# A change to a kernel

A Trainium2 kernel in raw Bass. Each change is traced through the code before it is run; then its result is given, and at the end why.

## The inputs

From the reference program:

~~~python
D_MODEL = 1024
BATCH = 1
SEQ = 512
DEPTH = 2
DEC_BATCH = 8
DEC_SEQ = 8
PAST_LEN = 1024
PAGE_SIZE = 128
N_MIXERS = 2
N_ATTN_LAYERS = (DEPTH + 1) // 2
N_RWKV_LAYERS = DEPTH // 2
HEAD_DIM = 64
N_HEADS = D_MODEL // HEAD_DIM
N_KV_HEADS = 4
GROUP = N_HEADS // N_KV_HEADS
WINDOW = 128
BLOCK = WINDOW
N_BUCKETS = 32
MAX_DISTANCE = 128
RWKV_HEAD = 64
RWKV_HEADS = D_MODEL // RWKV_HEAD
LORA_DECAY = 64
LORA_AAA = 64
LORA_MV = 32
LORA_GATE = 160
GN_EPS = 64e-5
D_FF = -(-8 * D_MODEL // (3 * 256)) * 256
ALPHA = (2 * DEPTH) ** 0.25
BETA = (8 * DEPTH) ** -0.25
LN_EPS = 1e-5
kernel_name = 'hybrid_swa_sink_rwkv7_deepnorm_step'
~~~

The reference program's inputs, by name, type and shape:

~~~text
x_prompt: float32 [1, 512, 1024]
x_sample: float32 [8, 8, 1024]
cache_win_k: float32 [1, 8, 128, 4, 64]
cache_win_v: float32 [1, 8, 128, 4, 64]
state_shift: float32 [1, 8, 1024]
state_wkv: float32 [1, 8, 16, 64, 64]
rel_bias: float32 [32, 16]
ln_g: float32 [2, 2, 1024]
ln_b: float32 [2, 2, 1024]
attn_w_qkv: float32 [1, 1024, 1536]
attn_b_qkv: float32 [1, 1536]
attn_w_o: float32 [1, 1024, 1024]
attn_b_o: float32 [1, 1024]
attn_sinks: float32 [1, 16]
rwkv_mix: float32 [1, 6, 1024]
rwkv_w_rkv: float32 [1, 3, 1024, 1024]
rwkv_w0: float32 [1, 1024]
rwkv_w1: float32 [1, 1024, 64]
rwkv_w2: float32 [1, 64, 1024]
rwkv_a0: float32 [1, 1024]
rwkv_a1: float32 [1, 1024, 64]
rwkv_a2: float32 [1, 64, 1024]
rwkv_v0: float32 [0, 1024]
rwkv_v1: float32 [0, 1024, 32]
rwkv_v2: float32 [0, 32, 1024]
rwkv_g1: float32 [1, 1024, 160]
rwkv_g2: float32 [1, 160, 1024]
rwkv_k_k: float32 [1, 1024]
rwkv_k_a: float32 [1, 1024]
rwkv_r_k: float32 [1, 16, 64]
rwkv_ln_w: float32 [1, 1024]
rwkv_ln_b: float32 [1, 1024]
rwkv_w_o: float32 [1, 1024, 1024]
ffn_w_gu: float32 [2, 1024, 5632]
ffn_w_down: float32 [2, 2816, 1024]
~~~

## The kernel

This version passes the check below. Parts that the changes do not touch are left out, as marked.

~~~python
from contextlib import ExitStack
import numpy as np
import concourse.bass as bass
from concourse import mybir
from concourse.alu_op_type import AluOpType as ALU
F32 = mybir.dt.float32
F32R = mybir.dt.float32r
ACT = mybir.ActivationFunctionType
AX_X = mybir.AxisListType.X
P = 128
D = 1024
KB = D // P
SEQ = 512
DB, DT = 8, 8
NS = DB * DT
T = SEQ + NS
TH = T // 2
HEADS = 16
KV = 4
GROUP = HEADS // KV
HD = 64
WIN = 128
# ... lines 23 to 28 left out
CH = 64
NCH = SEQ // CH
PADP = NCH * (CH + 1)
PADT = PADP + DB * (DT + 1)
NPAIR = HEADS // 2
LEVELS = 6
# ... lines 35 to 77 left out
    for level in range(LEVELS):
# ... lines 79 to 97 left out
def build_program(nc, ins, outs, scratch):
    cols, width = constant_layout()
    ctx = ExitStack()
    with ctx:
        def sb(name, shape, dt=F32):
            return ctx.enter_context(nc.sbuf_tensor(name, shape, dt))
        def sem(name):
            return ctx.enter_context(nc.semaphore(name))
        def region(*tensors):
            with ExitStack() as scope:
                return [scope.enter_context(nc.sbuf_tensor(n, s, d)) for n, s, d in tensors]
        cst = sb("cst", [P, width])
        def const(name):
            lo, hi = cols[name]
            return cst[:, lo:hi]
# ... lines 113 to 119 left out
        dense = [("x", [P, KB, T], F32), ("raw", [P, 2, KMAX, P], F32), ("wh", [P, 2, KMAX, P], F32R),
                 ("wl", [P, 2, KMAX, P], F32R), ("xh", [P, KB, T], F32R), ("xl", [P, KB, T], F32R),
                 ("lnw", [P, 5, T], F32)]
        NP2 = NPAIR // 2
        wkv1 = [("kk", [P, KB, T], F32), ("bb", [P, KB, T], F32), ("cc", [P, KB, PADT], F32),
                ("zr0", [P, NPAIR, 2, CH], F32), ("zbd0", [P, NPAIR, 2, CH], F32), ("bbd", [P, NPAIR, 2, CH], F32),
                ("kbd", [P, NPAIR, 2, CH], F32), ("vbd", [P, NPAIR, 2, CH], F32),
                ("btm", [P, NPAIR, P], F32), ("ktm", [P, NPAIR, P], F32), ("vtm", [P, NPAIR, P], F32),
                ("vtc", [P, NPAIR, CH], F32), ("lzb", [P, NPAIR, 2, CH], F32), ("lzk", [P, NPAIR, 2, CH], F32),
                ("pc0", [P, NPAIR, DB], F32), ("pc1", [P, NPAIR, DB], F32)]
        kk, bb, cc, zr0, zbd0, bbd, kbd, vbd, btm, ktm, vtm, vtc, lzb, lzk, pc0, pc1 = region(*wkv1)
# ... lines 131 to 135 left out
        xnat, prow, relb, onehot, toep_sb = region(("xnat", [P, 5, D], F32), ("prow", [P, D], F32),
                                           ("relb", [P, HEADS], F32), ("onehot", [NBUCKET + 1, TOEP], F32), ("toep_sb", [HEADS, TOEP], F32))
        (qkvT, biasT, bias_s, S, PT, vtok, ktok, kvnew, ck, cv, ckT, qs, stat) = region(
            ("qkvT", [P, QB, T], F32), ("biasT", [P, HEADS, 2 * WIN], F32), ("bias_s", [P, KEYS], F32),
# ... lines 140 to 142 left out
        hh, hl = region(("hh", [P, FB, T], F32R), ("hl", [P, FB, T], F32R))
        gbuf, hbuf = lnw[:, 0:2, :], lnw[:, 2:4, :]
        yout, = region(("yout", [P, 5, D], F32))
        rr, kx, vv = [ctx.enter_context(nc.sbuf_tensor(n, s, F32)) for n, s in (
            ("rr", [P, KB, T]), ("kx", [P, KB, T]), ("vv", [P, KB, T]))]
        xx, mf, mt, twa, wa2, shc, sho, sg, reset = region(
            ("xx", [P, KB, T], F32), ("mf", [P, 2, T], F32), ("mt", [P, 2, T], F32), ("twa", [P, T], F32),
            ("wa2", [P, D], F32), ("shc", [P, KB, 9], F32), ("sho", [9, D], F32),
            ("sg", [P, 2, T], F32), ("reset", [P, PADT], F32))
        g2a, g2b, sg_back, f_rk, f_dev, f_sq, f_sd, f_bon, f_gt = region(
            ("g2a", [P, D], F32), ("g2b", [L_GATE - P, D], F32), ("sg_back", [P, 2, T], F32), ("f_rk", [P, 2, T], F32), ("f_dev", [P, 3, T], F32),
            ("f_sq", [P, 2, T], F32), ("f_sd", [P, 2, T], F32), ("f_bon", [P, 3, T], F32), ("f_gt", [P, 2, T], F32))
# ... lines 155 to 172 stand in the diff
        def bkm(p, which):
            return cc[:, 2 * (p % 2) + which, 0:DB * HD]
        ps = ctx.enter_context(nc.psum_tensor("ps", [P, 8, 512], F32))
        halves = [(0, 0), (1, TH)]
        top, low = slice(0, HD), slice(HD, P)
        def two(ap):
            return ap.rearrange("p a (h n) -> p (a h) n", h=2)
        def acc(a):
            return ps[:, 2 * a:2 * a + 2, 0:TH]
        def col(row, j):
# ... lines 183 to 217 left out
        def ev(name):
            if name not in sems:
                sems[name] = sem(name)
            return sems[name]
# ... lines 222 to 227 left out
        def _(sp):
# ... lines 229 to 303 left out
            for p in range(NPAIR):
                if p >= 4:
                    sp.wait_ge(ev("s0_mm"), p - 3)
                for h, part in ((0, top), (1, low)):
                    for q in range(2):
                        sp.dma_start(cc[part, 2 * (p % 4) + q, 0:4 * P].rearrange("p (b x) -> p b x", b=4)[:, :, h * HD:(h + 1) * HD],
                                     ins["state_wkv"][0, 4 * q:4 * q + 4, 2 * p + h].rearrange("b v k -> v b k")).then_inc(ev(f"n0_in{p % 4}"), 16)
            sp.wait_ge(ev("state_kept"), STATE_STORES)
            square(PH["ro"], ins["rwkv_w_o"][0], x_back=True)
            ffn(PH["gu1"], PH["dn1"], 1)
        @block.gpsimd
        def _(pool):
            nc.gpsimd.memset(prow[:], 0.0).then_inc(ev("row_zero"), 1)
# ... lines 317 to 322 stand in the diff
                        pool.wait_ge(hi_done, 2 * i + (ph.n0 + s + 1))
                        nc.gpsimd.tensor_tensor(wl[:, s, 0:ph.kb, :], raw[:, s, 0:ph.kb, :],
                                                wh[:, s, 0:ph.kb, :].bitcast(F32), ALU.subtract).then_inc(raw_free, 1)
            for name in ("qkv", "wo", "gu0", "dn0", "r", "k", "v"):
# ... lines 327 to 343 stand in the diff
            def level_masks(c, levels):
                pool.wait_ge(ev("c_kv"), c + 1)
                for level in range(levels):
                    for g in range(2):
# ... lines 348 to 365 stand in the diff
            level_masks(NCH, 3)
            for t in range(KB + 1):
                if t < KB:
                    pool.wait_ge(ev("affine"), t + 1)
                    nc.gpsimd.tensor_tensor(f_dev[:, t % 3, :], f_dev[:, t % 3, :], f_bon[:, t % 3, :], ALU.add
                                            ).then_inc(ev("bonused"), 1)
                if t >= 1:
                    pool.wait_ge(op_hi, KB * OP["z"] + t)
                    nc.gpsimd.tensor_tensor(xl[:, t - 1, :], f_dev[:, (t - 1) % 3, :], xh[:, t - 1, :].bitcast(F32), ALU.subtract
                                            ).then_inc(op_ready, 1)
# ... lines 376 to 378 left out
        def _(pe):
            mm = nc.tensor.matmul
            ident = const("ident")
            def slab(a, s, kb, high, low_, k0, first, last):
                for k in range(kb):
                    for w, o in ((wh, high), (wh, low_), (wl, high)):
                        for b, t0 in halves:
                            out = mm(ps[:, 2 * a + b, 0:TH], w[:, s, k, :], o[:, k0 + k, t0:t0 + TH],
                                     start=(first and k == 0 and w is wh and o is high),
# ... lines 388 to 553 left out
            lora_in(1, [(lambda k: a1s[:, k, :], low, 4)])
# ... lines 555 to 558 left out
            lora_in(2, [(lambda k: g1s[:, k, 0:P], slice(0, P), 4), (lambda k: g1s[:, k, P:L_GATE], slice(0, L_GATE - P), 6)])
            pe.wait_ge(ev("proj_taken"), 1)
            pe.wait_ge(acc_free, PH["v"].m1 + 2)
            for i_l, part in enumerate((top, low)):
                for j in range(KB):
# ... lines 564 to 567 left out
                    mm(ps[:, b, :], wa2[part, j * P:(j + 1) * P], twa[part, 0:SEQ], start=True, stop=True)
                    mm(ps[:, b + 1, 0:NS], wa2[part, j * P:(j + 1) * P], twa[part, SEQ:T], start=True, stop=True).then_inc(ev("lora2_mm"), 1)
            for j in range(KB):
# ... lines 571 to 573 left out
                for b, t0 in halves:
                    out = mm(ps[:, 4 + 2 * (j % 2) + b, 0:TH], const("bdones"), ef2[:, j % 2, t0:t0 + TH], start=True, stop=True)
                out.then_inc(ev("kk_sum"), 1)
            pairs = [range(g * NP2, (g + 1) * NP2) for g in range(2)]
            def flat(ap):
                return ap.rearrange("p h t -> p (h t)")
            def gram_b(n, q):
                pe.wait_ge(ev("c_pre"), n + 1)
                for g in range(2):
                    for n_, p in enumerate(pairs[g]):
                        out = mm(ps[:, g, n_ * P:(n_ + 1) * P], flat(bbd[:, p]), flat(zr[q][:, p]), start=True, stop=True)
                    out.then_inc(ev("gb"), 1)
            def gram_k(n, q):
                pe.wait_ge(ev("c_kv"), n + 1)
                for g in range(2):
                    for n_, p in enumerate(pairs[g]):
                        out = mm(ps[:, 2 + g, n_ * P:(n_ + 1) * P], flat(kbd[:, p]), flat(zr[q][:, p]), start=True, stop=True)
                    out.then_inc(ev("gk"), 1)
            def token_major(n, first=False):
                for src, bank, name in ((vbd, 0, "tv"), (bbd, 4, "tb"), (kbd, 6, "tk")):
                    if name == "tb" and not first:
                        pe.wait_ge(ev("sadd"), 2 * n)
                    for g in range(2):
                        if name == "tv":
                            pe.wait_ge(ev("gram_b"), 2 * n + (g + 1))
                        for n_, p in enumerate(pairs[g]):
                            out = nc.tensor.transpose(ps[:, bank + g, n_ * P:(n_ + 1) * P], flat(src[:, p]), ident)
                        out.then_inc(ev(name), 1)
# ... lines 602 to 624 stand in the diff
                            if level < levels - 1:
# ... lines 626 to 637 stand in the diff
                            mm(o, flat(sbd[:, p]), const("ident2"), start=True, stop=False)
                        else:
# ... lines 640 to 652 stand in the diff
                for g in range(2):
                    pe.wait_ge(ev("sac"), 2 * c + (g + 1))
                    for n_, p in enumerate(pairs[g]):
                        o = ps[:, 4 + g, n_ * CH:(n_ + 1) * CH]
                        if not sample:
                            mm(o, flat(sbd[:, p]), zr[q][:, p, 1, :], start=True, stop=False)
                        mm(o, flat(sabd[:, p]), lrb[q][:, p, :], start=sample, stop=False)
                        out = mm(o, vtm[:, p, :], lrk[q][:, p, :], start=False, stop=True)
                    out.then_inc(ev("o"), 1)
                if sample:
                    return
                for g in range(2):
                    for n_, p in enumerate(pairs[g]):
                        o = ps[:, 6 + g, 256 + n_ * HD:256 + (n_ + 1) * HD]
                        mm(o, btm[:, p, :], sac[:, p, :], start=True, stop=False)
                        out = mm(o, ktm[:, p, :], vtc[:, p, :], start=False, stop=True)
                    out.then_inc(ev("st"), 1)
            def step(c, q, transposes=True):
                invert(c, LEVELS)
                state_step(c, q, LEVELS, ahead_b=lambda: gram_b(c + 1, 1 - q), ahead_k=lambda: gram_k(c + 1, 1 - q))
                if transposes:
                    token_major(c + 1)
            pe.wait_ge(ev("wkv_zero"), 1)
            gram_b(0, 0)
            gram_k(0, 0)
            token_major(0, first=True)
            with nc.tensor.Fori(0, NCH // 2 - 1) as i:
                for q in range(2):
                    step(2 * i + q, q)
            step(NCH - 2, 0)
            step(NCH - 1, 1, transposes=False)
            pe.wait_ge(ev("hats"), 1)
# ... lines 685 to 691 stand in the diff
            pe.wait_ge(ev("tok_b"), 2 * NCH + 2)
            pe.wait_ge(ev("tok_k"), 2 * NCH + 2)
            pe.wait_ge(ev("state_out"), 1)
            for t in range(NPAIR + 1):
                if t < NPAIR:
                    pe.wait_ge(ev(f"n0_in{t % 4}"), 64 * (t // 4 + 1))
                    if t >= 2:
                        pe.wait_ge(ev("s0bd"), t - 1)
                    for b in range(DB):
                        out = nc.tensor.transpose(ps[:, 4 + 2 * (t % 2) + b // 4, (b % 4) * P:(b % 4 + 1) * P], n0(t, b), ident)
                    out.then_inc(ev("s0_mm"), 1)
                if t >= 1:
# ... lines 704 to 707 left out
                    for b in range(DB):
                        at = b * 2 * DT
                        out = mm(ps[:, p % 2, at:at + 2 * DT].rearrange("p (z t) -> p z t", z=2),
# ... lines 711 to 715 left out
                    for b in range(DB):
                        out = mm(ps[:, 2 + p % 2, b * HD:(b + 1) * HD], s0bd[p % 2][:, b, :], dpc[:, b, :], start=True, stop=True)
                    out.then_inc(ev("sp_mm"), 1)
            pe.wait_ge(ev("zs_taken"), NPAIR)
            invert(NCH, 3)
            state_step(NCH, 0, 3, sample=True)
            for p in range(NPAIR):
# ... lines 723 to 726 left out
                mm(o, sabd[:, p].rearrange("p h v -> p (h v)"), bkm(p, 0), start=True, stop=False)
                mm(o, vtm[:, p, :], bkm(p, 1), start=False, stop=True).then_inc(ev("sst_mm"), 1)
            pe.wait_ge(ev("g2_in"), 64)
            for t in range(KB + 1):
                if t < KB:
# ... lines 732 to 734 left out
                    for src, bank in ((f_rk[:, t % 2], 0), (kk[:, t], 2)):
                        for b, t0 in halves:
                            out = mm(ps[:, bank + b, 0:TH], const("bdones"), src[:, t0:t0 + TH], start=True, stop=True)
# ... lines 738 to 756 left out
            for t in range(5):
                n_ = P if t < 4 else NS
# ... lines 759 to 767 left out
        def _(act):
# ... lines 769 to 793 left out
            def ffn(i_ffn):
                up = PH[f"gu{i_ffn}"]
                def body(i, last):
                    for q in range(2):
# ... lines 798 to 804 left out
                        A(hh[:, bass.ds(2 * i + q, 1), :], hbuf[:, q:q + 1, :], ACT.Copy).then_inc(hid_hi, 1)
# ... lines 806 to 816 left out
            def norm(i_ln, ph, gain, shift_row):
# ... lines 818 to 823 left out
                A(lnw[:, 1, :], lnw[:, 1, :], ACT.Sqrt, bias=const("eps")[:, 0:1]).then_inc(ev("ln_sd"), 1)
                for j in range(KB):
                    act.wait_ge(ev("ln_hat"), KB * i_ln + j + 1)
                    A(x[:, j, :], x[:, j, :], ACT.Identity, bias=col(shift_row, j), scale=col(gain, j)).then_inc(ev("ln_x"), 1)
                    if i_ln in (0, 2):
                        act.wait_ge(ev("ln_x"), KB * i_ln + j + 1)
                        A(xh[:, j, :], x[:, j, :], ACT.Copy).then_inc(op_hi, 1)
            for j in range(KB):
                act.wait_ge(ev("xT"), j + 1)
                A(x[:, j, 0:SEQ], ps[:, j % 4, :], ACT.Copy).then_inc(ev("xT_taken"), 1)
            act.wait_ge(ev("xT"), KB + 1)
            A(x[:, :, SEQ:T], ps[:, 4, :].rearrange("p (k n) -> p k n", k=KB), ACT.Copy).then_inc(ev("xT_taken"), 1)
# ... lines 836 to 838 left out
            for j in range(KB):
                A(xh[:, j, :], x[:, j, :], ACT.Copy).then_inc(op_hi, 1)
# ... lines 841 to 862 left out
            A(vtok[:, 2:4, :], ps[:, 7, :].rearrange("p (a n) -> p a n", a=2), ACT.Copy).then_inc(ev("tok_taken"), 1)
            act.wait_ge(ev("tok_taken"), 1)
            act.dma_start(outs["pk"].rearrange("a b w h d -> w (a b) (h d)"), ktok[:].unsqueeze(1)).then_inc(ev("kv_kept"), 16)
# ... lines 866 to 872 left out
            for t in range(U + 1):
# ... lines 874 to 880 left out
                if t >= 1:
                    u = t - 1
                    n_ = 1 if u < KV else 2
# ... lines 884 to 886 left out
                    A(PT[:, u % 2, 0:n_ * 512].rearrange("p (a n) -> p a n", a=n_), ps[:, 4:4 + n_, :], ACT.Copy).then_inc(ev("pt_taken"), 1)
# ... lines 888 to 916 left out
            act.dma_start(wa2[top, :], ins["rwkv_w2"][0]).then_inc(ev("lora_w_in"), 16)
            act.dma_start(wa2[low, :], ins["rwkv_a2"][0]).then_inc(ev("lora_w_in"), 16)
            def mixed_high(step):
                for j in range(KB):
                    act.wait_ge(ev("mt"), KB * step + j + 1)
                    A(xh[:, j, :], mt[:, j % 2, :], ACT.Copy).then_inc(op_hi, 1)
            def take_into(dst):
                def take(blk, s):
                    A(two(dst[:, bass.ds(blk, 1), :]), acc(s), ACT.Copy).then_inc(acc_free, 1)
# ... lines 926 to 928 left out
            A(sho[:].rearrange("p (a n) -> p a n", a=2), ps[0:9, 6:8, :], ACT.Copy).then_inc(ev("sh_taken"), 1)
# ... lines 930 to 935 left out
            A(twa[top].rearrange("p (h n) -> p h n", h=2), ps[top, 4:6, 0:TH], ACT.Tanh).then_inc(ev("lora_out"), 1)
# ... lines 937 to 939 left out
            A(twa[low].rearrange("p (h n) -> p h n", h=2), ps[low, 4:6, 0:TH], ACT.Copy).then_inc(ev("lora_out"), 1)
# ... lines 941 to 955 left out
            for j in range(KB):
# ... lines 957 to 959 left out
                A(bb[:, j, SEQ:T], ps[:, b + 1, 0:NS], ACT.Sigmoid, bias=col(R_A0, j)).then_inc(ev("lora2_taken"), 1)
            act.wait_ge(ev("shift_kept"), 64)
            for t in range(KB + 1):
# ... lines 963 to 968 left out
                if t >= 1:
# ... lines 970 to 973 left out
                    A(nrm[j % 2].rearrange("p (h n) -> p h n", h=2), ps[:, 4 + 2 * (j % 2):6 + 2 * (j % 2), 0:TH], ACT.Sqrt
                      ).then_inc(ev("kk_root"), 1)
            def chunk_exp(c, sample=False, first=False):
                if not first:
# ... lines 978 to 986 left out
                else:
                    A(ef[:, 0], cc[:, :, bass.ds(c * (CH + 1) + 1, CH)], ACT.Exp, scale=-KAPPA)
                    A(ef[:, 1], cc[:, :, bass.ds(c * (CH + 1), CH)], ACT.Exp, scale=-KAPPA)
                    out = A(ef[:, 2], cc[:, :, bass.ds(c * (CH + 1) + 1, CH)], ACT.Exp, scale=KAPPA)
                out.then_inc(ev("c_exp"), 1)
            def token_major(n):
                for dst, name, bank, taken in ((vtm, "tv", 0, "tok_v"), (btm, "tb", 4, "tok_b"), (ktm, "tk", 6, "tok_k")):
                    for g in range(2):
                        act.wait_ge(ev(name), 2 * n + (g + 1))
                        pr = slice(g * NP2, (g + 1) * NP2)
                        bk = ps[:, bank + g, :].rearrange("p (a n) -> p a n", a=NP2)
                        if name == "tv":
                            A(vtc[top, pr, :], bk[top, :, 0:HD], ACT.Copy)
                            A(vtc[low, pr, :], bk[low, :, HD:P], ACT.Copy)
                        A(dst[:, pr, :], bk, ACT.Copy).then_inc(ev(taken), 1)
            def invert(c, levels, ahead=None):
# ... lines 1003 to 1018 stand in the diff
                for g in range(2):
# ... lines 1020 to 1026 stand in the diff
            with nc.scalar.Fori(0, NCH - 1) as c:
                step(c)
            step(NCH - 1, sample_next=True)
            act.wait_ge(ev("state_mm"), 1)
            A(stat_out[:], ps[:, 0, :].rearrange("p (a n) -> p a n", a=NPAIR), ACT.Copy).then_inc(ev("state_out"), 1)
            act.wait_ge(ev("state_out"), 1)
            for h, part in ((0, top), (1, low)):
                act.dma_start(outs["pw"].rearrange("a b (p h) v k -> h v (a b p) k", h=2)[h], stat_out[part]).then_inc(ev("state_kept"), 16)
            for t in range(NPAIR + 1):
                if t < NPAIR:
                    act.wait_ge(ev("s0_mm"), t + 1)
                    if t >= 2:
                        act.wait_ge(ev("sp_mm"), t - 1)
                    A(s0bd[t % 2].rearrange("p (q b) n -> p q (b n)", q=2), ps[:, 4 + 2 * (t % 2):6 + 2 * (t % 2), :], ACT.Copy
                      ).then_inc(ev("s0bd"), 1)
                if t >= 1:
                    act.wait_ge(ev("sp_mm"), t)
                    A(spc[:, t - 1], ps[:, 2 + (t - 1) % 2, :].rearrange("p (b n) -> p b n", b=DB), ACT.Copy).then_inc(ev("s0_done"), 1)
            invert(NCH, 3)
            for p in range(NPAIR):
                act.wait_ge(ev("sst"), p + 1)
                for h, part in ((0, top), (1, low)):
# ... lines 1049 to 1057 left out
            for t in range(KB + 2):
                if t < KB:
# ... lines 1060 to 1066 left out
                    A(h2(f_gt[:, t % 2, :]), ps[:, 6:8, 0:TH], ACT.Copy).then_inc(ev("gate"), 1)
# ... lines 1068 to 1070 left out
                    A(h2(f_sd[:, t % 2, :]), ps[:, 4:6, 0:TH], ACT.Sqrt, bias=const("eps")[:, 1:2], scale=1.0 / HD).then_inc(ev("sd"), 1)
# ... lines 1072 to 1075 left out
                if t >= 2:
                    act.wait_ge(ev("z"), t - 1)
                    A(xh[:, t - 2, :], f_dev[:, (t - 2) % 3, :], ACT.Copy).then_inc(op_hi, 1)
# ... lines 1079 to 1086 left out
            for t in range(5):
                n_ = P if t < 4 else NS
                act.wait_ge(ev("y_mm"), t + 1)
                A(yout[0:n_, t, :].rearrange("p (a n) -> p a n", a=2), ps[0:n_, 2 * (t % 2):2 * (t % 2) + 2, :], ACT.Copy).then_inc(ev("y_taken"), 1)
                act.wait_ge(ev("y_taken"), t + 1)
                dst = outs["yp"][0, t * P:(t + 1) * P, :] if t < 4 else outs["ys"].rearrange("b t d -> (b t) d")
                act.dma_start(dst, yout[0:n_, t, :]).then_inc(stored, 16)
# ... lines 1094 to 1096 left out
        def _(dve):
# ... lines 1098 to 1104 left out
            def split_low(j):
                V.tensor_tensor(xl[:, j, :], x[:, j, :], xh[:, j, :].bitcast(F32), ALU.subtract).then_inc(op_ready, 1)
            def add_blocks(ph, i_x):
                per = 2 if ph.ffn_down else 1
                dve.wait_ge(ev("x_scaled"), i_x)
                with V.Fori(0, KB // 2) as i:
                    for a in range(2):
                        dve.wait_ge(wslot_free, i * (2 * per) + (ph.n0 + per * (a + 1) + 2))
                        blk = two(x[:, bass.ds(2 * i + a, 1), :])
                        V.tensor_tensor(blk, blk, acc(a), ALU.add).then_inc(acc_free, 1)
            def norm(i_ln):
# ... lines 1116 to 1120 left out
                V.tensor_tensor(var.rearrange("p (h n) -> p h n", h=2), ps[:, 6:8, 0:TH],
                                tmp.rearrange("p (h n) -> p h n", h=2), ALU.subtract).then_inc(ev("ln_var"), 1)
                dve.wait_ge(ev("ln_sd"), i_ln + 1)
                link(V.reciprocal(tmp, var))
                for j in range(KB):
                    link(V.tensor_tensor(x[:, j, :], x[:, j, :], mean, ALU.subtract))
                    V.tensor_tensor(x[:, j, :], x[:, j, :], tmp, ALU.mult).then_inc(ev("ln_hat"), 1)
# ... lines 1128 to 1137 left out
            def ffn(i_ffn):
                up = PH[f"gu{i_ffn}"]
                with V.Fori(0, FB // 2) as i:
                    for q in range(2):
# ... lines 1142 to 1149 left out
                        V.tensor_tensor(hl[:, bass.ds(2 * i + q, 1), :], hbuf[:, q:q + 1, :],
                                        hh[:, bass.ds(2 * i + q, 1), :].bitcast(F32), ALU.subtract).then_inc(hid_lo, 1)
# ... lines 1152 to 1156 left out
            V.tensor_scalar(omka[:], prm[:, :, R_KA], -1.0, 1.0, ALU.mult, ALU.add).then_inc(ev("setup_taken"), 1)
# ... lines 1158 to 1161 left out
            V.tensor_scalar(sink_s[:], sink_s[:], -1.0, None, ALU.mult).then_inc(ev("setup_taken"), 1)
# ... lines 1163 to 1168 left out
            with V.Fori(0, QB // 2) as i:
                for a in range(2):
                    dve.wait_ge(wslot_free, 2 * i + (a + 3))
                    V.tensor_scalar(two(qkvT[:, bass.ds(2 * i + a, 1), :]), acc(a), bqkv[:, bass.ds(2 * i + a, 1)], None,
                                    ALU.add).then_inc(acc_free, 1)
# ... lines 1174 to 1176 left out
            for t in range(U + 3):
                if t < U:
# ... lines 1179 to 1191 left out
                    st = stat[:, slot]
# ... lines 1193 to 1195 left out
                    V.tensor_tensor(st[:, 2, 0:GROUP], st[:, 0, 0:GROUP], sink[:, g * GROUP:(g + 1) * GROUP],
                                    ALU.subtract).then_inc(ev("s_max"), 1)
                if 1 <= t <= U:
# ... lines 1199 to 1201 left out
                    st = stat[:, slot]
# ... lines 1203 to 1207 left out
                if t >= 4 and t % 2 == 0:
                    pair = (t - 4) // 2
                    qb, G = pair // 2, pair % 2
                    blk, tok = slice(G * GROUP, (G + 1) * GROUP), slice(qb * WIN, (qb + 1) * WIN)
# ... lines 1212 to 1214 left out
                    V.tensor_tensor(xl[:, blk, tok], bank, xh[:, blk, tok].bitcast(F32), ALU.subtract).then_inc(ev("o_taken"), 1)
# ... lines 1216 to 1221 left out
            st = stat[:, 0]
            sc = S[:, 0, :].rearrange("p (b w) -> p b w", b=DB)
            for q in range(3):
                n_ = 3 if q < 2 else 2
# ... lines 1226 to 1231 left out
            V.tensor_scalar(st[:, 2, :], st[:, 0, :], sink_s[:], None, ALU.subtract).then_inc(ev("ss_max"), 1)
# ... lines 1233 to 1235 left out
            V.tensor_tensor(sc, sc, st[:, 4, :].unsqueeze(2).to_broadcast([P, DB, KEYS]), ALU.mult).then_inc(ev("s_probs"), 1)
# ... lines 1237 to 1239 left out
            V.tensor_tensor(xl[:, :, SEQ:T], bank, xh[:, :, SEQ:T].bitcast(F32), ALU.subtract).then_inc(ev("att_ready"), 1)
# ... lines 1241 to 1287 left out
            for j in range(KB):
                V.tensor_tensor_scan(cc[:, j, :], reset[:], cc[:, j, :], 0.0, ALU.mult, ALU.add)
            for j in range(KB):
                nr = nrm[j % 2]
# ... lines 1292 to 1294 left out
                V.tensor_tensor(kk[:, j, :], kk[:, j, :], nr, ALU.mult).then_inc(ev("kk_norm"), 1)
            dve.wait_ge(ev("lora2_taken"), 2 * KB)
            dve.wait_ge(ev("kk_norm"), KB)
            for j in range(KB):
                nr = nrm[j % 2]
                link(V.tensor_scalar(nr, bb[:, j, :], col(R_KA, j), omka[:, j:j + 1], ALU.mult, ALU.add))
                V.tensor_tensor(kx[:, j, :], kx[:, j, :], nr, ALU.mult)
                V.tensor_tensor(bb[:, j, :], kk[:, j, :], bb[:, j, :], ALU.mult).then_inc(ev("prep"), 1)
            def chunk_pre(c, q, sample=False):
                tok = bass.ds(c * CH, CH)
                dve.wait_ge(ev("c_exp"), c + 1)
                V.tensor_tensor(zr[q][:, :, 1, :], rr[:, :, tok], ef[:, 0], ALU.mult)
                V.scalar_tensor_tensor(zr[q][:, :, 0, :], kk[:, :, tok], -1.0, ef[:, 1], ALU.mult, ALU.mult
# ... lines 1308 to 1310 left out
                else:
                    V.tensor_copy(pc[q][:, :, 0:1], ef[:, 0, :, CH - 1:CH])
                for h, part in ((0, top), (1, low)):
                    V.tensor_tensor(bbd[part, :, h, :], bb[part, :, tok], ef[part, 2], ALU.mult)
                dve.wait_ge(ev("z_done"), c + 1)
                V.tensor_copy(zbd[q][top, :, 0, :], zr[q][top, :, 0, :])
                V.tensor_copy(zbd[q][low, :, 1, :], zr[q][low, :, 0, :]).then_inc(ev("c_pre"), 1)
            def gram_masks(n, q, src, full, comp, name, sample=False, first=False):
                kind = "s" if sample else "p"
                strict, incl = const("strict_" + kind), const("incl_" + kind)
                for g in range(2):
                    dve.wait_ge(ev("g" + name), 2 * n + (g + 1))
                    pr = slice(g * NP2, (g + 1) * NP2)
                    gram = ps[:, src + g, :].rearrange("p (a z t) -> p a z t", a=NP2, z=2)
# ... lines 1325 to 1331 stand in the diff
                    for h in range(2):
                        out = V.tensor_tensor(full[:, pr, h, :], gram[:, :, 0, :],
                                              strict[:, h * CH:(h + 1) * CH].unsqueeze(1).to_broadcast([P, NP2, CH]), ALU.mult)
                    out.then_inc(ev("gram_" + name), 1)
            def invert(c, levels, ahead=None):
# ... lines 1337 to 1360 stand in the diff
                prs = [slice(g * NP2, (g + 1) * NP2) for g in range(2)]
# ... lines 1362 to 1367 stand in the diff
                    dve.wait_ge(ev("sa"), 2 * c + (g + 1))
                    bank = quarter(6, 0, g)
                    V.tensor_copy(sac[:, pr, :], bank)
                    V.tensor_copy(sabd[top, pr, 0, :], bank[top])
                    V.tensor_copy(sabd[low, pr, 1, :], bank[low]).then_inc(ev("sac"), 1)
                if ahead_k:
                    ahead_k()
                for g, pr in enumerate(prs):
                    dve.wait_ge(ev("o"), 2 * c + (g + 1))
                    if sample:
                        V.tensor_tensor(kk[:, pr, bass.ds(c * CH, CH)], quarter(4, 0, g), ef[:, 0, pr, :], ALU.add)
                    else:
                        V.tensor_scalar(kk[:, pr, bass.ds(c * CH, CH)], quarter(4, 0, g), 1.0, None, ALU.mult)
                if sample:
                    return
                for g, pr in enumerate(prs):
                    dve.wait_ge(ev("st"), 2 * c + (g + 1))
                    V.tensor_tensor(S_c[:, pr, :], S_c[:, pr, :], quarter(6, 1, g), ALU.add).then_inc(ev("sadd"), 1)
                for g, pr in enumerate(prs):
                    dve.wait_ge(ev("sadd"), 2 * c + (g + 1))
                    V.tensor_tensor(S_c[:, pr, :], S_c[:, pr, :], pc[q][:, pr, 0:1].to_broadcast([P, NP2, HD]), ALU.mult
                                    ).then_inc(ev("sup"), 1)
            def step(c, q, sample_next=False):
                invert(c, LEVELS, lambda: chunk_pre(c + 1, 1 - q, sample_next))
                state_step(c, q,
                           ahead_b=lambda: gram_masks(c + 1, 1 - q, 0, lzb, lrb, "b", sample_next),
# ... lines 1394 to 1396 left out
            gram_masks(0, 0, 0, lzb, lrb, "b", first=True)
            gram_masks(0, 0, 2, lzk, lrk, "k", first=True)
            with V.Fori(0, NCH // 2 - 1) as i:
                for q in range(2):
                    step(2 * i + q, q)
            step(NCH - 2, 0)
            step(NCH - 1, 1, sample_next=True)
            for t in (bbd, kbd):
                for p in range(NPAIR):
                    out = V.tensor_tensor(t[:, p].rearrange("p h (b t) -> p h b t", t=DT),
                                          t[:, p].rearrange("p h (b t) -> p h b t", t=DT),
                                          pc[0][:, p, :].unsqueeze(1).unsqueeze(3).to_broadcast([P, 2, DB, DT]), ALU.mult)
            out.then_inc(ev("hats"), 1)
            for p in range(NPAIR):
                if p >= 1:
                    dve.wait_ge(ev("sp_mm"), p)
                V.tensor_tensor(dpc[:], const("ident2").unsqueeze(1).to_broadcast([P, DB, HD]),
                                pc[0][:, p, :].unsqueeze(2).to_broadcast([P, DB, HD]), ALU.mult).then_inc(ev("dpc"), 1)
                dve.wait_ge(ev("zs_mm"), p + 1)
                bank = ps[:, p % 2, 0:P].rearrange("p (b z t) -> p b z t", b=DB, z=2)
                V.tensor_copy(sbd[top, p, 0, :].rearrange("p (b t) -> p b t", b=DB), bank[top, :, 0, :])
# ... lines 1418 to 1434 left out
            for t in range(KB + 3):
# ... lines 1436 to 1438 left out
                if 1 <= t <= KB:
# ... lines 1440 to 1445 left out
                    V.tensor_tensor(h2(f_bon[:, u % 3, :]), ps[:, 0:2, 0:TH], h2(vv[:, u, :]), ALU.mult).then_inc(ev("bon"), 1)
                if 2 <= t <= KB + 1:
# ... lines 1448 to 1450 left out
                    V.tensor_tensor(f_dev[:, u % 3, :], f_dev[:, u % 3, :], f_sd[:, u % 2, :], ALU.mult).then_inc(ev("hat"), 1)
                if t >= 3:
# ... lines 1453 to 1455 left out
                    V.tensor_tensor(f_dev[:, u % 3, :], f_dev[:, u % 3, :], f_gt[:, u % 2, :], ALU.mult).then_inc(ev("z"), 1)
# ... lines 1457 to 1488 left out
~~~

## The check

Each version is built for the chip and then run in the instruction-level simulator with its race detector on. The run must end, and the outputs must be finite and agree with the reference within bounds. A version can fail by a data race, a semaphore race, a deadlock, NaN or inf, wrong values, a read of memory that it has not written, or a refusal by the build. The simulator fills memory that was never written with NaN and refuses most reads of bytes that still belong to an earlier tile.

## Change 1, to the kernel above

~~~diff
--- before.py
+++ after.py
@@ -155,18 +155,21 @@
         ef, lrb0, lrb1, lrk0, lrk1, zr1, zbd1 = [ctx.enter_context(nc.sbuf_tensor(n, s, F32)) for n, s in (
             ("ef", [P, 3, KB, CH]), ("lrb0", [P, NPAIR, CH]), ("lrb1", [P, NPAIR, CH]), ("lrk0", [P, NPAIR, CH]),
             ("lrk1", [P, NPAIR, CH]), ("zr1", [P, NPAIR, 2, CH]), ("zbd1", [P, NPAIR, 2, CH]))]
-        lm, xc, xtb, yc, ybd, S_c, sbd = region(
-            ("lm", [P, NPAIR, P], F32), ("xc", [P, 2, 2, NP2, CH], F32), ("xtb", [P, NPAIR, 2, CH], F32),
-            ("yc", [P, NPAIR, CH], F32), ("ybd", [P, NPAIR, 2, CH], F32), ("S_c", [P, NPAIR, HD], F32),
+        lm, xc, xtb, yc, ybd = region(
+            ("lm", [P, NPAIR, P], F32R), ("xc", [P, 2, 2, NP2, CH], F32R), ("xtb", [P, NPAIR, 2, CH], F32R),
+            ("yc", [P, NPAIR, CH], F32R), ("ybd", [P, NPAIR, 2, CH], F32R))
+        lm0, _, xtf, uc, imx, S_c, sbd = region(
+            ("lm0", [P, NPAIR, P], F32), ("xc_pad", [P, 2, 2, NP2, CH], F32), ("xtf", [P, NPAIR, 2, CH], F32),
+            ("uc", [P, NPAIR, CH], F32), ("imx", [P, NPAIR, 2, CH], F32), ("S_c", [P, NPAIR, HD], F32),
             ("sbd", [P, NPAIR, 2, HD], F32))
         zr, zbd, pc, lrb, lrk = (zr0, zr1), (zbd0, zbd1), (pc0, pc1), (lrb0, lrb1), (lrk0, lrk1)
-        uc, sac, sabd = yc, yc, ybd
-        kt = lm.rearrange("p a n -> p (a n)")[:, 0:NPAIR * CH].rearrange("p (a n) -> p a n", a=NPAIR)
+        xf, sac, sabd = lm0, uc, imx
+        kt = lm0.rearrange("p a n -> p (a n)")[:, 0:NPAIR * CH].rearrange("p (a n) -> p a n", a=NPAIR)
         s0bd = [t.rearrange("p a h n -> p (a h n)").rearrange("p (b n) -> p b n", b=DB) for t in (zr1, zbd1)]
         dpc, stat_out = lrk1, lrb1
         spc = bb[:, :, 0:SEQ].rearrange("p a (b k) -> p a b k", b=DB)
         ef2 = ef[:].rearrange("p a k n -> p (a k n)")[:, 0:2 * T].rearrange("p (a n) -> p a n", a=2)
-        nrm = [t.rearrange("p a b -> p (a b)")[:, 0:T] for t in (lm[:], xtb[:].rearrange("p a h n -> p a (h n)"))]
+        nrm = [t.rearrange("p a b -> p (a b)")[:, 0:T] for t in (lm0[:], xtf[:].rearrange("p a h n -> p a (h n)"))]
         def n0(p, b):
             at = (b % 4) * P
             return cc[:, 2 * (p % 4) + b // 4, at:at + P]
@@ -317,6 +320,7 @@
             nc.gpsimd.memset(relb[:], NEG).then_inc(ev("row_zero"), 1)
             for at, free in enumerate((raw_free, wslot_free, acc_free, gate_free, up_free, hid_hi)):
                 nc.gpsimd.memset(credit[:, at:at + 1], 0.0).then_inc(free, 2)
+            ident = const("ident")
             def split_low(ph):
                 with nc.gpsimd.Fori(0, ph.slabs // 2) as i:
                     for s in range(2):
@@ -327,17 +331,19 @@
                 split_low(PH[name])
             pool.wait_ge(ev("prep"), KB)
             pool.wait_ge(ev("shift_kept"), 64)
-            for t in (ybd, xtb, bbd, zbd[0], zbd[1], S_c):
+            for t in (imx, xtf, bbd, zbd[0], zbd[1], S_c):
                 nc.gpsimd.memset(t[:], 0.0)
             for g in range(2):
-                nc.gpsimd.memset(sbd[:, g * NP2:(g + 1) * NP2], 0.0).then_inc(ev(f"sbd{g}"), 1)
+                nc.gpsimd.memset(sbd[:, g * NP2:(g + 1) * NP2], 0.0).then_inc(ev("sbd"), 1)
             nc.gpsimd.memset(pc[0][:], 0.0).then_inc(ev("wkv_zero"), 1)
-            def keys_values(n):
+            def keys_values(n, first=False):
                 tok = bass.ds(n * CH, CH)
                 own = const("headmask").unsqueeze(1).unsqueeze(3).to_broadcast([P, NPAIR, 2, CH])
                 pool.wait_ge(ev("c_exp"), n + 1)
+                nc.gpsimd.tensor_tensor(vbd[:], vv[:, :, tok].unsqueeze(2).to_broadcast([P, NPAIR, 2, CH]), own, ALU.mult)
+                if not first:
+                    pool.wait_ge(ev("fix"), 2 * n)
                 nc.gpsimd.tensor_tensor(kt, kx[:, :, tok], ef[:, 2], ALU.mult).then_inc(ev("kt"), 1)
-                nc.gpsimd.tensor_tensor(vbd[:], vv[:, :, tok].unsqueeze(2).to_broadcast([P, NPAIR, 2, CH]), own, ALU.mult)
                 pool.wait_ge(ev("kt"), n + 1)
                 nc.gpsimd.tensor_tensor(kbd[:], kt.unsqueeze(2).to_broadcast([P, NPAIR, 2, CH]), own, ALU.mult
                                         ).then_inc(ev("c_kv"), 1)
@@ -348,18 +354,22 @@
                         if level == 0:
                             pool.wait_ge(ev("gram_b"), 2 * c + (g + 1))
                         else:
-                            pool.wait_ge(ev(f"y{g}"), c * LEVELS + level)
+                            pool.wait_ge(ev("y"), (c * LEVELS + level) * 2 + (g - 1))
                         pr = slice(g * NP2, (g + 1) * NP2)
                         nc.gpsimd.tensor_tensor(
-                            lm[:, pr, :], lzb[:, pr].rearrange("p a h t -> p a (h t)"),
+                            (lm if level else lm0)[:, pr, :], lzb[:, pr].rearrange("p a h t -> p a (h t)"),
                             const("levels")[:, level * P:(level + 1) * P].unsqueeze(1).to_broadcast([P, NP2, P]),
-                            ALU.mult).then_inc(ev(f"lm{g}"), 1)
+                            ALU.mult).then_inc(ev("lm"), 1)
+                eye = ident.unsqueeze(1).to_broadcast([P, NP2, P])
+                for g in range(2):
+                    pr = slice(g * NP2, (g + 1) * NP2)
+                    pool.wait_ge(ev("xf"), 2 * c + (g + 1))
+                    nc.gpsimd.tensor_tensor(imx[:, pr].rearrange("p a h t -> p a (h t)"), eye, xf[:, pr, :], ALU.subtract
+                                            ).then_inc(ev("imx"), 1)
             def step(c):
                 level_masks(c, LEVELS)
-                for g in range(2):
-                    pool.wait_ge(ev(f"y{g}"), c * LEVELS + LEVELS)
                 keys_values(c + 1)
-            keys_values(0)
+            keys_values(0, first=True)
             with nc.gpsimd.Fori(0, NCH) as c:
                 step(c)
             nc.gpsimd.memset(cc[:, :, 0:SEQ], 0.0).then_inc(ev("n0_zero"), 1)
@@ -602,23 +612,23 @@
             def invert(c, levels):
                 for level in range(levels):
                     for g in range(2):
-                        pe.wait_ge(ev(f"lm{g}"), c * LEVELS + level + 1)
+                        pe.wait_ge(ev("lm"), (c * LEVELS + level + 1) * 2 + (g - 1))
                         if level == 0:
                             pe.wait_ge(ev("tok_b"), 2 * c + g + 1)
                         else:
-                            pe.wait_ge(ev(f"xup{g}"), c * LEVELS + level)
+                            pe.wait_ge(ev("xup"), (c * LEVELS + level) * 2 + (g - 1))
                             if level > 1:
-                                pe.wait_ge(ev(f"yc{g}"), c * (LEVELS - 1) + level - 1)
+                                pe.wait_ge(ev("yc"), (c * (LEVELS - 1) + level - 1) * 2 + (g - 1))
                         for n_, p in enumerate(pairs[g]):
-                            out = mm(ps[:, 4 + g, n_ * CH:(n_ + 1) * CH], lm[:, p, :],
-                                     const("ident2") if level == 0 else xc[:, g, 0, n_, :], start=True, stop=True)
-                        out.then_inc(ev(f"y{g}"), 1)
+                            out = mm(ps[:, 4 + g, n_ * CH:(n_ + 1) * CH], (lm if level else lm0)[:, p, :],
+                                     xc[:, g, 0, n_, :] if level else const("ident2"), start=True, stop=True)
+                        out.then_inc(ev("y"), 1)
                     if level == 0:
                         continue
                     for g in range(2):
-                        pe.wait_ge(ev(f"yc{g}"), c * (LEVELS - 1) + level)
-                        pe.wait_ge(ev(f"ybd{g}"), c * (LEVELS - 1) + level)
-                        pe.wait_ge(ev(f"xtb{g}"), c * LEVELS + level)
+                        pe.wait_ge(ev("yc"), (c * (LEVELS - 1) + level) * 2 + (g - 1))
+                        pe.wait_ge(ev("ybd"), (c * (LEVELS - 1) + level) * 2 + (g - 1))
+                        pe.wait_ge(ev("xtb"), (c * LEVELS + level) * 2 + (g - 1))
                         if level == 1:
                             pe.wait_ge(ev("tok_k"), 2 * c + g + 1)
                         for n_, p in enumerate(pairs[g]):
@@ -626,12 +636,28 @@
                                 mm(ps[:, 6 + g, n_ * CH:(n_ + 1) * CH], flat(xtb[:, p]), yc[:, p, :], start=True, stop=True)
                             out = mm(ps[:, 6 + g, 256 + n_ * CH:256 + (n_ + 1) * CH], flat(ybd[:, p]),
                                      xc[:, g, 1, n_, :], start=True, stop=True)
-                        out.then_inc(ev(f"xm{g}"), 1)
+                        out.then_inc(ev("xm"), 1)
+                for g in range(2):
+                    pe.wait_ge(ev("xtb"), (c * LEVELS + levels) * 2 + (g - 1))
+                    for n_, p in enumerate(pairs[g]):
+                        out = nc.tensor.transpose(ps[:, 4 + g, n_ * P:(n_ + 1) * P], flat(xtb[:, p]).bitcast(F32), ident)
+                    out.then_inc(ev("xx_mm"), 1)
+                for g in range(2):
+                    pe.wait_ge(ev("xf"), 2 * c + (g + 1))
+                    for n_, p in enumerate(pairs[g]):
+                        out = mm(ps[:, 6 + g, n_ * P:(n_ + 1) * P], flat(lzb[:, p]), xf[:, p, :], start=True, stop=True)
+                    out.then_inc(ev("lx"), 1)
+            def refine(c):
+                for g in range(2):
+                    pe.wait_ge(ev("res"), 2 * c + (g + 1))
+                    for n_, p in enumerate(pairs[g]):
+                        out = mm(ps[:, 6 + g, n_ * CH:(n_ + 1) * CH], lm[:, p, :], xc[:, g, 1, n_, :], start=True, stop=True)
+                    out.then_inc(ev("fix"), 1)
             def state_step(c, q, levels, sample=False, ahead_b=None, ahead_k=None):
                 for g in range(2):
                     pe.wait_ge(ev("gram_k"), 2 * c + (g + 1))
                     pe.wait_ge(ev("tok_v"), 2 * c + g + 1)
-                    pe.wait_ge(ev(f"sbd{g}"), c + 1)
+                    pe.wait_ge(ev("sbd"), (c + 1) * 2 + (g - 1))
                     for n_, p in enumerate(pairs[g]):
                         o = ps[:, 4 + g, 256 + n_ * HD:256 + (n_ + 1) * HD]
                         if sample:
@@ -640,13 +666,14 @@
                             mm(o, flat(zbd[q][:, p]), S_c[:, p, :], start=True, stop=False)
                         out = mm(o, flat(lzk[:, p]), vtc[:, p, :], start=False, stop=True)
                     out.then_inc(ev("u"), 1)
+                refine(c)
                 if ahead_b:
                     ahead_b()
                 for g in range(2):
                     pe.wait_ge(ev("uc"), 2 * c + (g + 1))
-                    pe.wait_ge(ev(f"xtb{g}"), c * LEVELS + levels)
+                    pe.wait_ge(ev("xtf"), 2 * c + (g + 1))
                     for n_, p in enumerate(pairs[g]):
-                        out = mm(ps[:, 6 + g, n_ * HD:(n_ + 1) * HD], flat(xtb[:, p]), uc[:, p, :], start=True, stop=True)
+                        out = mm(ps[:, 6 + g, n_ * HD:(n_ + 1) * HD], flat(xtf[:, p]), uc[:, p, :], start=True, stop=True)
                     out.then_inc(ev("sa"), 1)
                 if ahead_k:
                     ahead_k()
@@ -685,7 +712,7 @@
             token_major(NCH)
             pe.wait_ge(ev("tok_v"), 2 * NCH + 2)
             for g in range(2):
-                pe.wait_ge(ev(f"sbd{g}"), NCH + 1)
+                pe.wait_ge(ev("sbd"), 2 * (NCH + 1) - 1 + g)
             for p in range(NPAIR):
                 out = mm(ps[:, 0, p * HD:(p + 1) * HD], flat(sbd[:, p]), const("ident2"), start=True, stop=True)
             out.then_inc(ev("state_mm"), 1)
@@ -1003,16 +1030,20 @@
                 for level in range(levels):
                     if level >= 1:
                         for g in range(2):
-                            act.wait_ge(ev(f"y{g}"), c * LEVELS + level + 1)
+                            act.wait_ge(ev("y"), (c * LEVELS + level + 1) * 2 + (g - 1))
                             A(yc[:, g * NP2:(g + 1) * NP2, :], ps[:, 4 + g, 0:256].rearrange("p (a n) -> p a n", a=NP2),
-                              ACT.Copy).then_inc(ev(f"yc{g}"), 1)
+                              ACT.Copy).then_inc(ev("yc"), 1)
                     for g in range(2):
-                        act.wait_ge(ev(f"xup{g}"), c * LEVELS + level + 1)
+                        act.wait_ge(ev("xup"), (c * LEVELS + level + 1) * 2 + (g - 1))
                         pr = slice(g * NP2, (g + 1) * NP2)
-                        A(xtb[top, pr, 0, :], xc[top, g, 1], ACT.Copy)
-                        A(xtb[low, pr, 1, :], xc[low, g, 1], ACT.Copy).then_inc(ev(f"xtb{g}"), 1)
+                        A(xtb[top, pr, 0, :], xc[top, g, 1].bitcast(F32), ACT.Copy)
+                        A(xtb[low, pr, 1, :], xc[low, g, 1].bitcast(F32), ACT.Copy).then_inc(ev("xtb"), 1)
                     if level == 1 and ahead:
                         ahead()
+                for g in range(2):
+                    act.wait_ge(ev("xx_mm"), 2 * c + (g + 1))
+                    A(xf[:, g * NP2:(g + 1) * NP2, :], ps[:, 4 + g, :].rearrange("p (a n) -> p a n", a=NP2), ACT.Copy
+                      ).then_inc(ev("xf"), 1)
             def step(c, sample_next=False):
                 invert(c, LEVELS, lambda: chunk_exp(c + 1, sample_next))
                 token_major(c + 1)
@@ -1020,7 +1051,7 @@
                     act.wait_ge(ev("sup"), 2 * c + (g + 1))
                     pr = slice(g * NP2, (g + 1) * NP2)
                     A(sbd[top, pr, 0, :], S_c[top, pr, :], ACT.Copy)
-                    A(sbd[low, pr, 1, :], S_c[low, pr, :], ACT.Copy).then_inc(ev(f"sbd{g}"), 1)
+                    A(sbd[low, pr, 1, :], S_c[low, pr, :], ACT.Copy).then_inc(ev("sbd"), 1)
             act.wait_ge(ev("prep"), KB)
             chunk_exp(0, first=True)
             token_major(0)
@@ -1325,7 +1356,7 @@
                     V.tensor_tensor(comp[q][:, pr, :], gram[:, :, 1, :], incl.unsqueeze(1).to_broadcast([P, NP2, CH]), ALU.mult)
                     if name == "b":
                         if not first:
-                            dve.wait_ge(ev(f"xtb{g}"), n * LEVELS)
+                            dve.wait_ge(ev("xtb"), (n * LEVELS) * 2 + (g - 1))
                         V.tensor_tensor(xc[:, g, 1], gram[:, :, 0, :],
                                         const("level0").unsqueeze(1).to_broadcast([P, NP2, CH]), ALU.mult
                                         ).then_inc(ev("x0"), 1)
@@ -1337,24 +1368,30 @@
                 eye = const("ident2").unsqueeze(1).to_broadcast([P, NP2, CH])
                 for g in range(2):
                     dve.wait_ge(ev("x0"), 2 * c + (g + 1))
-                    V.tensor_tensor(xc[:, g, 1], xc[:, g, 1], eye, ALU.add)
-                    dve.wait_ge(ev(f"y{g}"), c * LEVELS + 1)
+                    V.tensor_tensor(xc[:, g, 1], xc[:, g, 1].bitcast(F32), eye, ALU.add)
+                    dve.wait_ge(ev("y"), (c * LEVELS + 1) * 2 + (g - 1))
                     V.tensor_tensor(xc[:, g, 0], ps[:, 4 + g, 0:256].rearrange("p (a t) -> p a t", a=NP2), eye, ALU.add
-                                    ).then_inc(ev(f"xup{g}"), 1)
+                                    ).then_inc(ev("xup"), 1)
                 for level in range(1, levels):
                     for g in range(2):
                         pr = slice(g * NP2, (g + 1) * NP2)
-                        dve.wait_ge(ev(f"yc{g}"), c * (LEVELS - 1) + level)
-                        V.tensor_copy(ybd[top, pr, 0, :], yc[top, pr, :])
-                        V.tensor_copy(ybd[low, pr, 1, :], yc[low, pr, :]).then_inc(ev(f"ybd{g}"), 1)
+                        dve.wait_ge(ev("yc"), (c * (LEVELS - 1) + level) * 2 + (g - 1))
+                        V.tensor_copy(ybd[top, pr, 0, :], yc[top, pr, :].bitcast(F32))
+                        V.tensor_copy(ybd[low, pr, 1, :], yc[low, pr, :].bitcast(F32)).then_inc(ev("ybd"), 1)
                     for g in range(2):
                         half = 1 if level == levels - 1 else 0
-                        dve.wait_ge(ev(f"xm{g}"), c * (LEVELS - 1) + level)
+                        dve.wait_ge(ev("xm"), (c * (LEVELS - 1) + level) * 2 + (g - 1))
                         cur = xc[:, g, half:].rearrange("p x a t -> p (x a) t")
-                        V.tensor_tensor(cur, cur, ps[:, 6 + g, half * 256:].rearrange("p (a t) -> p a t", t=CH), ALU.add
-                                        ).then_inc(ev(f"xup{g}"), 1)
+                        V.tensor_tensor(cur, cur.bitcast(F32), ps[:, 6 + g, half * 256:].rearrange("p (a t) -> p a t", t=CH), ALU.add
+                                        ).then_inc(ev("xup"), 1)
                     if level == 3 and ahead:
                         ahead()
+                for g in range(2):
+                    pr = slice(g * NP2, (g + 1) * NP2)
+                    dve.wait_ge(ev("lx"), 2 * c + (g + 1))
+                    dve.wait_ge(ev("imx"), 2 * c + (g + 1))
+                    V.tensor_tensor(lm[:, pr, :], ps[:, 6 + g, :].rearrange("p (a n) -> p a n", a=NP2),
+                                    imx[:, pr].rearrange("p a h t -> p a (h t)"), ALU.add).then_inc(ev("res"), 1)
             def state_step(c, q, sample=False, ahead_b=None, ahead_k=None):
                 def quarter(bank, half, g):
                     return ps[:, bank + g, half * 256:(half + 1) * 256].rearrange("p (a t) -> p a t", a=NP2)
@@ -1362,6 +1399,11 @@
                 for g, pr in enumerate(prs):
                     dve.wait_ge(ev("u"), 2 * c + (g + 1))
                     V.tensor_copy(uc[:, pr, :], quarter(4, 1, g)).then_inc(ev("uc"), 1)
+                for g, pr in enumerate(prs):
+                    dve.wait_ge(ev("fix"), 2 * c + (g + 1))
+                    V.tensor_tensor(xtf[top, pr, 0, :], xtb[top, pr, 0, :].bitcast(F32), quarter(6, 0, g)[top], ALU.add)
+                    V.tensor_tensor(xtf[low, pr, 1, :], xtb[low, pr, 1, :].bitcast(F32), quarter(6, 0, g)[low], ALU.add
+                                    ).then_inc(ev("xtf"), 1)
                 if ahead_b:
                     ahead_b()
                 for g, pr in enumerate(prs):
~~~

### Trace

1. The diff, hunk by hunk.
 - Allocation: one `region` becomes two, `lm, xc, xtb, yc, ybd` as F32R and `lm0, _, xtf, uc, imx, S_c, sbd` as F32. `xf` is `lm0`, `sac` is `uc`, `sabd` is `imx`, and `kt` and `nrm` move to the F32 names.
 - Pool setup: memsets through `imx` and `xtf`; one `sbd` semaphore.
 - Pool `keys_values`: `vbd` moves first, and a `fix` wait replaces the removed `y{g}` waits.
 - Pool `level_masks`: merged counts, `lm0` at level 0, and a new `imx` loop.
 - PE `invert`: merged counts, new transposes into banks 4 and 5 (`xx_mm`), new products into banks 6 and 7 (`lx`), and `refine` (`fix`).
 - PE `state_step`: calls `refine`, and `sa` reads `xtf`. The state read uses the merged `sbd`.
 - ACT: merged counts, bitcasts, and a copy of banks 4 and 5 to `xf`.
 - DVE: merged counts, the residual into `lm` (`res`), and the correction into `xtf`.

2. Addresses. `region` enters its tensors in a scope that closes before returning, so two consecutive calls start at the same address. Bytes per partition: `lm` 4096, `xc` 4096, `xtb` 4096, `yc` 2048, `ybd` 4096. The second list has the same sizes in the same order, with `xc_pad` as filler. Hence `lm0`/`lm`, `xtf`/`xtb`, `uc`/`yc` and `imx`/`ybd` are byte-for-byte aliases, and `S_c`, `sbd` keep their old offsets. The total is unchanged. Every hazard below is taken over bytes, not names.

3. Initial contents. Are the off-diagonal blocks of `xtb` and `ybd` written before use? `for t in (imx, xtf, ...)` memsets those bytes under the alias. Later writes to `xtb`, `xtf`, `ybd` and `sabd` touch diagonal blocks only. `imx` is written whole, as `eye - xf`; `xf` transposes a block-diagonal matrix, so its off-diagonal stays 0. Zeros survive.

4. Merged counts. `y` is raised by PE alone, g0 then g1 per level. Group g at level L of chunk c is increment number 2(6c+L)+g+1. The ACT wait `(c * LEVELS + level + 1) * 2 + (g - 1)` equals that. c=0, L=0: 1 and 2; c=3, L=2: 41 and 42; last sample level, c=8, L=2: 101 and 102. The `yc`, `ybd`, `xm` waits use five per chunk: c=8, level 2 gives 83 and 84, matching 80 earlier plus 4. `lm`, `xup` and `xtb` each have one incrementing engine in the same order.

5. Can `sbd` be met by different increments? Pool raises it to 1 and 2; ACT raises it next after `sup`, which follows `u`, after PE has waited for both 1 and 2. So ACT makes 3 and 4 strictly later. The final wait, `2 * (NCH + 1) - 1 + g`, is 17 and 18: two by Pool, sixteen by ACT.

6. `lm` bytes through one chunk. Level 0 goes in as `lm0`; level 1 waits `y` for that group before overwriting, and so on to level 5. ACT overwrites with `xf` after `xx_mm`, which PE issues after the level-5 `y`. The Trainium skill's tensor-engine page says matmuls start and complete in program order, so that read is over. DVE overwrites `xf` only after `lx` and `imx`, its two readers. `refine` reads after `res`. `kt` overwrites the first half only after `pool.wait_ge(ev("fix"), 2 * n)`; n=1 asks for 2, both groups of chunk 0. Level 0 of the next chunk follows the `c_kv` wait, when the read of `kt` has ended. Chain closed.

7. Removed `y{g}` waits. They protected `lm` from `kt`; `fix` is later on PE than every `y` of that chunk. `vbd` now precedes `fix`, but Pool has already waited for `xf`, after PE's chunk-c transposes of `vbd`. No live reader remains.

8. `ybd`/`imx` bytes. Pool writes after `xf`, hence after the last `xm` has read `ybd`. DVE reads them for `res`, and later, after `sa`, writes `sabd`. PE reads `sabd` for `o`; the next `ybd` follows `yc` level 1 of chunk c+1, behind PE's `o`.

9. `xtb`/`xtf` bytes and `xc`. `xtf` is an exact in-place add after `fix`; both earlier PE readers precede it. `sa` waits `xtf` 2c+g+1. The next `xtb` needs `xup` of c+1, which needs a `y` issued after `sa`. `refine` is a new reader of `xc[:, g, 1]`, while `gram_masks` for c+1 overwrites it behind an `xtb` wait. Is that a race? On DVE `ahead_b()` stands after the `fix` waits for both groups, so the overwrite follows. `lzb`, newly read by `lx`, is covered the same way. `uc` overwrites `yc` after `u`, past the last `xm`.

10. PSUM. Transposes fill 4×128 columns, one whole bank. Bank 4+g was read by ACT for `yc`, which ACT issued before the `xtb` awaited. `lx` fills bank 6+g after `xf`, which follows the DVE `xup` read through `xtb`. `u` writes bank 4+g after PE waited `xf` for both groups in the `lx` loop. `refine` writes bank 6+g after `res` for that g; `sa` rewrites it after `xtf` for that g. While DVE reads bank 4+g for `uc`, PE's next work is in banks 6, 7, then 0, 1. `o` waits `sac`, after `uc`. No concurrent bank appears.

11. Cycles. Pool's `imx` needs `xf`; ACT's `xf` needs `xx_mm`; PE needs final `xtb`. DVE `res` needs `lx` and `imx`; PE `refine` needs `res` and `u`; Pool's `keys_values` needs `fix`; PE's `ahead_k` needs `c_kv`, after `refine`. `u` needs `gram_k` of c, made a step earlier. The order is acyclic. For the sample, c=8: `refine` runs unconditionally on PE, the DVE correction likewise, and `level_masks(NCH, 3)` supplies `imx`.

12. Arithmetic. With B in `lzb`, X=(I-Bᵀ)⁻¹; `xtb` holds Xᵀ and `xf` holds X. `lx` is BᵀX, so `res` is (I-X)+BᵀX, the residual R. `refine` gives RᵀXᵀ, the Newton correction of Xᵀ. The F32R error is squared away, and the sample's three levels solve the 8-token blocks.

13. Operands. Level 0 pairs F32 `lm0` with F32 `ident2`; later levels and `refine` pair F32R with F32R; `lx`, `sa`, `o` and `st` are F32 pairs. The transpose bitcasts to F32. DVE takes at most one PSUM input in the new adds; Pool touches SBUF only. F32R bytes are written through F32R names, except the zeros memset under aliases and the other writes through the F32 aliases, such as `imx`'s; the Trainium skill does not say whether a builder objects to that.

14. Forecast. No ordering fault was found. The riskiest new access is `refine` reading `xc[:, g, 1]` and `lm` while the next chunk prepares them; the `fix` waits on DVE and Pool close it. The remaining doubt is a builder check on F32R aliases or the omitted waits. The version is expected to pass.

Verdict before the run: it passes the check (chance of passing: 84 in 100).

### Result

The version read memory that it had not written, or went out of bounds.

~~~text
RuntimeError: Attempt to read data for sbuf tensor xtb (id: 87) accessed memory that's potentially conflicting with
  - xtf (line 108, 
~~~

## Trying a fix

The message, cut after `xtf (line 108,`, reports a read through `xtb` (id 87) of bytes still held by `xtf`. Line 108 is likely where `region` creates tensors. Pool zeroes both matrices through `xtf` and `imx`, while ACT and DVE write only the diagonal blocks of `xtb` and `ybd`. PE's `flat(xtb[:, p])` therefore reads off-diagonal zeros owned by `xtf`. The two-region allocation sets this off. The same slip awaits at `flat(ybd[:, p])`, whose zeros belong to `imx`, and at `flat(xtf[:, p])` once `xtb` owns its own. Every full read by a matmul needs all its bytes written under its name. `imx` is fully written each chunk and free after `res`, so it can hold the F32 corrected inverse until `sa`. `ybd` must be written whole. Extra allocations might not fit, and an F32R result would round the correction.

~~~diff
--- before.py
+++ after.py
@@ -332,6 +332,8 @@
             pool.wait_ge(ev("prep"), KB)
             pool.wait_ge(ev("shift_kept"), 64)
-            for t in (imx, xtf, bbd, zbd[0], zbd[1], S_c):
+            for t in (imx, bbd, zbd[0], zbd[1], S_c):
                 nc.gpsimd.memset(t[:], 0.0)
+            zero_src = ident.unsqueeze(1).to_broadcast([P, NPAIR, P])
+            nc.gpsimd.tensor_tensor(xtb[:].rearrange("p a h t -> p a (h t)"), zero_src, zero_src, ALU.subtract)
             for g in range(2):
                 nc.gpsimd.memset(sbd[:, g * NP2:(g + 1) * NP2], 0.0).then_inc(ev("sbd"), 1)
@@ -674,5 +676,5 @@
                     pe.wait_ge(ev("xtf"), 2 * c + (g + 1))
                     for n_, p in enumerate(pairs[g]):
-                        out = mm(ps[:, 6 + g, n_ * HD:(n_ + 1) * HD], flat(xtf[:, p]), uc[:, p, :], start=True, stop=True)
+                        out = mm(ps[:, 6 + g, n_ * HD:(n_ + 1) * HD], flat(imx[:, p]), uc[:, p, :], start=True, stop=True)
                     out.then_inc(ev("sa"), 1)
                 if ahead_k:
@@ -1377,6 +1379,7 @@
                         pr = slice(g * NP2, (g + 1) * NP2)
                         dve.wait_ge(ev("yc"), (c * (LEVELS - 1) + level) * 2 + (g - 1))
-                        V.tensor_copy(ybd[top, pr, 0, :], yc[top, pr, :].bitcast(F32))
-                        V.tensor_copy(ybd[low, pr, 1, :], yc[low, pr, :].bitcast(F32)).then_inc(ev("ybd"), 1)
+                        V.tensor_tensor(ybd[:, pr], yc[:, pr, :].bitcast(F32).unsqueeze(2).to_broadcast([P, NP2, 2, CH]),
+                                        const("headmask").unsqueeze(1).unsqueeze(3).to_broadcast([P, NP2, 2, CH]), ALU.mult
+                                        ).then_inc(ev("ybd"), 1)
                     for g in range(2):
                         half = 1 if level == levels - 1 else 0
@@ -1402,6 +1405,6 @@
                 for g, pr in enumerate(prs):
                     dve.wait_ge(ev("fix"), 2 * c + (g + 1))
-                    V.tensor_tensor(xtf[top, pr, 0, :], xtb[top, pr, 0, :].bitcast(F32), quarter(6, 0, g)[top], ALU.add)
-                    V.tensor_tensor(xtf[low, pr, 1, :], xtb[low, pr, 1, :].bitcast(F32), quarter(6, 0, g)[low], ALU.add
+                    V.tensor_tensor(imx[top, pr, 0, :], xtb[top, pr, 0, :].bitcast(F32), quarter(6, 0, g)[top], ALU.add)
+                    V.tensor_tensor(imx[low, pr, 1, :], xtb[low, pr, 1, :].bitcast(F32), quarter(6, 0, g)[low], ALU.add
                                     ).then_inc(ev("xtf"), 1)
                 if ahead_b:
~~~

`xtb` now owns its zeros, and `ybd` is written whole after each `yc`. The corrected inverse uses `imx`, whose off-diagonal is already zero; `sa` for a group reads it before DVE writes `sabd` there. All counts and the allocation total stay. The risks are the masked F32R write on DVE, the Pool subtraction that writes F32R zeros, and a hidden value or race fault. These operations resemble accepted ones, so a pass is more likely than not. Chance of passing: 80 in 100.

The patched version passed the check.

The run confirms that the patched version meets the ownership rule for `xtb`, `ybd` and `imx`; no run tested a hunk alone, and the patched version was not run on a chip. By the code the operand values are the same as before, provided that `headmask`, whose definition is left out, holds 1 on each head's own half and 0 on the other; so the patch only quiets the check. It keeps the whole change. The `imx` memset is left without a reader. That an F32R result `would round the correction` was not tested.

## Why change 1 failed

The rule that decides the case is the check's own: it refuses bytes that still belong to another tile, and a tile's zero blocks count like any others. In the passing kernel before the change, memset, writes and reads all used `xtb` and `ybd`, which protected the full-width reads. That the refused read is PE's at level 1 of chunk 0 is likely; the message does not name it.

By the code a chip would read the same zeros (not run).

The trace in hindsight. Step 3 went wrong. It saw that the loop `memsets those bytes under the alias` and closed with `Zeros survive.` It tested the values in the bytes and assumed that a write through `xtf` makes them readable as `xtb`. Step 2 compounded it by taking every hazard `over bytes, not names`.

The printed code showed the fault: after the edit, the only writers named `xtb` are the two ACT copies of diagonal blocks, beside a full-width read.

Step 13 met the point again in `the zeros memset under aliases` but treated it as a builder's type question, and step 14 left it as a residual doubt and wrongly expected a pass. The recounted semaphore values (41 and 42, 83 and 84, 101 and 102, 17 and 18) and the byte sizes hold.

To carry over. When a change gives one area a second tensor name, check for each read that every byte in its access pattern was last written under the name that reads it, the zero blocks around partial writes included; for most reads, bytes with the right value do not satisfy this simulator.
